# A change to a kernel

A Trainium2 kernel in Tile for eight cores. Each change is traced through the code before it is run; then its result is given, and at the end why.

## The inputs

From the reference program:

~~~python
D_MODEL = 2048
BATCH = 1
SEQ = 256
DEPTH = 2
CHUNK = 64
EPS = 1e-6
D_POOL = D_MODEL // 2
POOL_WINDOWS = (2, 4, 8, 16)
N_POOL_GROUPS = len(POOL_WINDOWS)
POOL_GROUP = D_POOL // N_POOL_GROUPS
D_CONV = D_MODEL // 2
CONV_K = 31
D_AB_IN = D_POOL + 2 * D_CONV
D_SHORT = D_MODEL
SHORT_K = 3
D_FF = 4 * D_MODEL
N_EVEN = (DEPTH + 1) // 2
N_ODD = DEPTH // 2
DEPTH_2 = 1
N_ATT_HEADS = 8
HEAD_DIM = 128
ATT_WIDTH = N_ATT_HEADS * HEAD_DIM
MOBA_BLOCK = 256
MOBA_TOPK = 3
Q_CHUNK = 128
N_SGU_GROUPS = 8
SGU_GROUP_DIM = 128
SGU_WIDTH = N_SGU_GROUPS * SGU_GROUP_DIM
SGU_CHUNK = 128
IN_SPLITS = (ATT_WIDTH, ATT_WIDTH, ATT_WIDTH, ATT_WIDTH,
             SGU_WIDTH, SGU_WIDTH, SGU_WIDTH,
             D_MODEL, D_MODEL)
IN_WIDTH = 4 * ATT_WIDTH + 3 * SGU_WIDTH + 2 * D_MODEL
NEG_INF = -1e30
_drawn_inputs = setup_float32
def setup_float32(seed=0):
    out = dict(first_inputs(seed))
    for name, value in second_inputs(seed + 1).items():
        if name != "x":
            out[name + "_2"] = value
    return out
def setup_float32(seed=0):
    import zlib
    import numpy as np
    out = dict(_drawn_inputs(seed))
    spreads = {}
    factors = {'ffn_pre_g': 2.84,
     'ffn_post_g': 3.299,
     'conv_ln_g': 4.443,
     'conv_ln_b': 5.141,
     'norm_g_2': 8.0,
     'q_norm_g_2': 30.011,
     'k_norm_g_2': 30.722,
     'sgu_norm_g_2': 27.69,
     'b_spatial_2': 5.959}
    for name, (base, spread) in spreads.items():
        noise = np.random.default_rng([zlib.crc32(name.encode()), seed]).standard_normal(out[name].shape)
        drawn = base * np.exp(spread * noise) if base else spread * noise
        out[name] = __import__('jax').numpy.asarray(drawn.astype(out[name].dtype))
    for name, factor in factors.items():
        out[name] = (out[name] * factor).astype(out[name].dtype)
    return out
def setup_inputs():
    return {k: jnp.asarray(v).astype(jnp.bfloat16) for k, v in setup_float32(0).items()}
~~~

## The kernel

This version passes the check below.

~~~python
import numpy as np
import ml_dtypes
from concourse import mybir
import concourse.bass as bass
BF = mybir.dt.bfloat16
F32 = mybir.dt.float32
OP = mybir.AluOpType
ACT = mybir.ActivationFunctionType
AX = mybir.AxisListType
GROUPS = [list(range(8))]
EPS = 1e-6
D = 2048
KT = 16
GELU_C = 0.7978845608028654
SCALE = 128.0 ** -0.5
N_CHUNK_BUFS = 27
def input_shard_spec():
    a8 = ("core_a", "core_b", "hbm")
    return {
        "pool_w": (None, ("core_a", "core_b"), "hbm", None),
        "pool_scale": (None, ("core_a", "core_b")),
        "conv_w": (None, None, a8),
        "conv_b": (None, a8),
        "conv_ln_g": (None, a8),
        "conv_ln_b": (None, a8),
        "sc_conv_w": (None, None, a8),
        "sc_w_out": (None, a8, None),
        "ffn_w1": (None, None, a8),
        "ffn_w2": (None, a8, None),
        "w_spatial_2": (None, a8, None, None),
        "b_spatial_2": (None, a8, None),
        "w_proj_a_2": (None, None, a8),
        "w_proj_b_2": (None, None, a8),
        "w_out_2": (None, None, a8),
    }
def _tables():
    eye = np.eye(128)
    t = np.arange(128)
    causal = np.where(t[None, :] <= t[:, None], 0.0, -1e30)
    tri = (t[:, None] <= t[None, :]).astype(np.float64)
    const = np.concatenate([eye, np.zeros((128, 128)), causal, tri], axis=1)
    bands = []
    for w in (2, 4, 8, 16):
        s = t[:, None]
        d = t[None, :]
        band = ((s <= d) & (s > d - w)).astype(np.float64)
        first = band / np.minimum(d + 1, w) - eye
        later = band / w - eye
        prev = ((s - 128) > d - w).astype(np.float64) / w
        bands.append(np.concatenate([first, later, prev], axis=1))
    bands = np.concatenate([bands[r // 2] for r in range(8)], axis=0)
    return const.astype(ml_dtypes.bfloat16), bands.astype(ml_dtypes.bfloat16)
def kernel(tc, ins, outs):
    nc = tc.nc
    out = outs[0]
    PE, V, S, P = nc.tensor, nc.vector, nc.scalar, nc.gpsimd
    const_np, band_np = _tables()
    const_d = nc.inline_tensor(const_np, name="consts_tbl")
    band_d = nc.inline_tensor(band_np, name="bands_tbl")
    from contextlib import ExitStack
    with ExitStack() as es:
        cp = es.enter_context(tc.sbuf_pool(name="cp", bufs=1))
        wp = es.enter_context(tc.sbuf_pool(name="wp", bufs=N_CHUNK_BUFS))
        ap = es.enter_context(tc.sbuf_pool(name="ap", bufs=1))
        tp = es.enter_context(tc.sbuf_pool(name="tp", bufs=2))
        pm = es.enter_context(tc.psum_pool(name="pm", bufs=5))
        ps = es.enter_context(tc.psum_pool(name="ps", bufs=3))
        E = mybir.EngineType
        es.enter_context(tc.manual_schedule(engines={E.PE, E.Activation, E.DVE, E.Pool}))
        wdmas = []
        def hold(ins_, behind):
            tc.add_manual_dep(
                ins_.ins,
                behind.ins.name,
                mybir.DependencyInfo(mybir.DependencyClass.Sync, mybir.DependencyReason.DATA),
                reason="weight stream order",
            )
        sources = {}
        gates = {
            7: ("st_0",), 11: ("m0_0",), 16: ("m0_1",), 25: ("cm0_1",), 27: ("f0_0",),
            34: ("cf0_0",), 36: ("f0_1",), 40: ("cf0_1",), 41: ("m1_0",), 45: ("cm1_0",), 46: ("m1_1",), 55: ("f1_0",), 64: ("f1_1",),
            68: ("cf1_1",),
        }
        def wload(view_out, view_in):
            ins_ = nc.sync.dma_start(out=view_out, in_=view_in)
            n = len(wdmas)
            depth = 3
            if n >= depth:
                hold(ins_, wdmas[-depth])
            for name in gates.get(n, ()):
                for src in sources[name]:
                    hold(ins_, src)
            wdmas.append(ins_)
        def chunk():
            return wp.tile([128, 2048], BF, name="w")
        def load_rows(src):
            t = chunk()
            wload(t[:], src)
            return t
        def load_parts(src, kt, n):
            t = chunk()
            v = t[:].rearrange("p (k c) -> p k c", k=kt)
            sv = src.rearrange("(k p) c -> p k c", p=128)
            step = kt if n >= 256 else kt // 2
            for k in range(0, kt, step):
                wload(v[:, k : k + step, :], sv[:, k : k + step, :])
                yield v
        def load_cols(src, kt, n):
            return list(load_parts(src, kt, n))[-1]
        def mm(o, l, r, start, stop):
            PE.matmul(o, lhsT=l, rhs=r, start=start, stop=stop)
        evac_flip = [0]
        def copy(o, i):
            evac_flip[0] ^= 1
            if evac_flip[0]:
                return V.tensor_copy(o, i)
            return S.activation(o, i, ACT.Copy)
        def rsqrt(dst, src, scale=1.0):
            S.activation(dst, src, ACT.Ln, bias=eps_t[0 : dst.shape[0], :], scale=scale)
            S.activation(dst, dst, ACT.Exp, scale=-0.5)
        def sigmoid(dst, src):
            V.tensor_scalar(dst, src, -40.0, None, OP.max)
            S.activation(dst, dst, ACT.Exp, scale=-1.0)
            S.activation(dst, dst, ACT.Ln, bias=one_t[0 : dst.shape[0], :])
            S.activation(dst, dst, ACT.Exp, scale=-1.0)
        def warm(n):
            pt = ps.tile([128, 128], F32, name="st")
            for i in range(n):
                mm(pt[:], ones_1[:], ones_1[:], True, True)
        def bcast(col, n=16):
            return col.unsqueeze(2).to_broadcast([128, col.shape[1], n])
        blocks = {}
        def open_block(stream, dsts):
            ctx = tc.collective(replica_groups=GROUPS, shared_outs=dsts, sems=len(dsts), stream=stream)
            blocks[stream] = [ctx.__enter__(), 0, ctx]
        def send(dst, src, stream, name=None, **kw):
            cc, i, ctx = blocks[stream]
            blocks[stream][1] = i + 1
            inc = cc.remote_dma_broadcast_einops(dst, src, remote_sem=cc.sems[i], **kw)
            cc.wait_inc(cc.sems[i], inc, acquire=[dst])
            if i == 0:
                ctx.__exit__(None, None, None)
            if name:
                sources[name] = [P.memset(tp.tile([1, 1], F32, name="tick")[:], 0.0)]
        eps_t = cp.tile([128, 1], F32, name="eps_t")
        V.memset(eps_t[:], EPS)
        one_t = cp.tile([128, 1], F32, name="one_t")
        V.memset(one_t[:], 1.0)
        S.preload_act_table_set("natural_log_exp_and_others")
        cst = cp.tile([128, 512], BF, name="cst")
        ident = cst[:, 0:128]
        mask = cst[:, 128:384]
        tri = cst[:, 384:512]
        S.dma_start(out=cst[:, 0:128], in_=const_d[:, 0:128])
        hT = [ap.tile([128, 8, KT, 16], BF, name=f"hT{h}") for h in range(2)]
        sta = [ap.tile([8, 2, 128], F32, name=f"sta{h}") for h in range(2)]
        snd = [ap.tile([128, 8, KT, 16], BF, name=f"snd{h}") for h in range(2)]
        rcv = [ap.tile([128, 8, KT, 16], BF, name=f"rcv{h}") for h in range(2)]
        xf = [chunk() for h in range(2)]
        nc.sync.dma_start(out=xf[0][:], in_=ins["x"][0, 0:128, :])
        pid = nc.sync.partition_id()
        open_block("in", [sta[0][:], sta[1][:]])
        cw_r = cp.tile([32, 128], BF, name="cw_r")
        V.memset(cw_r[:], 0.0)
        g1r = cp.tile([128, 128], BF, name="g1r")
        g1s = cp.tile([32, 128], BF, name="g1s")
        for n, nm in enumerate(("mix_pre_g", "mix_post_g", "ffn_pre_g", "ffn_post_g")):
            dst = g1s[:] if n == 3 else g1r[32 * n : 32 * n + 32, :]
            S.dma_start(out=dst, in_=ins[nm].rearrange("l (k p) -> (l k) p", p=128))
            if n == 0:
                S.dma_start(out=xf[1][:], in_=ins["x"][0, 128:256, :])
        g2r = cp.tile([32, 128], BF, name="g2r")
        V.memset(g2r[:], 0.0)
        rows = [
            (ins["conv_ln_g"][:, :], 1),
            (ins["conv_ln_b"][:, :], 1),
            (ins["pool_scale"].rearrange("l (k p) -> (l k) p", p=128), 2),
            (ins["norm_g_2"].rearrange("l (k p) -> (l k) p", p=128), 16),
            (ins["sc_conv_w"].rearrange("l s (k p) -> (l s k) p", p=128), 6),
            (ins["q_norm_g_2"][:, :], 1),
            (ins["k_norm_g_2"][:, :], 1),
        ]
        offs = [sum(n for _, n in rows[:i]) for i in range(len(rows))]
        for (src, n), o in zip(rows, offs):
            P.dma_start(out=g2r[o : o + n, :], in_=src)
        C_LG, C_LB, C_PS, C_N2, C_SC, C_Q, C_K = offs
        nc.sync.dma_start(out=cw_r[0:31, :], in_=ins["conv_w"][0, :, :])
        nc.sync.dma_start(out=cw_r[31:32, :], in_=ins["conv_b"][:, :])
        wz = [None] * 3
        wz[2] = load_cols(ins["ab_w_in"][0, :, bass.ds(pid * 128 + 2048, 128)], 16, 128)
        wz[1] = load_cols(ins["ab_w_in"][0, :, bass.ds(pid * 128 + 1024, 128)], 16, 128)
        wz[0] = load_cols(ins["ab_w_in"][0, :, bass.ds(pid * 128, 128)], 16, 128)
        xo = cp.tile([32, D], BF, name="xo")
        bands = cp.tile([128, 3, 128], BF, name="bands")
        nc.sync.dma_start(out=bands[:].rearrange("p a b -> p (a b)"), in_=band_d[bass.ds(pid * 128, 128), :])
        pw = cp.tile([128, 256], BF, name="pw")
        nc.sync.dma_start(out=pw[:], in_=ins["pool_w"][0, 0, :, :])
        wo0 = [load_rows(ins["ab_w_out"][0, bass.ds((pid >> 1) * 256, 128), :])]
        nc.sync.dma_start(out=xo[:], in_=ins["x"][0].rearrange("(h t) d -> h t d", h=2)[:, bass.ds(pid * 16, 16), :])
        ones_d = cp.tile([128, 128], BF, name="ones_d")
        V.memset(ones_d[:], 1.0 / 2048)
        ones_h = cp.tile([128, 128], BF, name="ones_h")
        V.memset(ones_h[:], 1.0 / 128)
        ones_1 = cp.tile([128, 128], BF, name="ones_1")
        V.memset(ones_1[:], 1.0)
        ones_x = cp.tile([128, 128], F32, name="ones_x")
        V.memset(ones_x[:], 1.0 / 2048)
        ones_ln = cp.tile([8, 128], F32, name="ones_ln")
        V.memset(ones_ln[:], 1.0 / 1024)
        G1 = cp.tile([128, 128], F32, name="G1")
        G2 = cp.tile([128, 32], F32, name="G2")
        CW = cp.tile([128, 32], F32, name="CW")
        def load_gains(raw, g, lo, hi):
            n = hi - lo
            pt = ps.tile([128, n], BF, name="st")
            PE.transpose(pt[:], raw[lo:hi, :], cst[lo:hi, lo:hi])
            V.tensor_copy(g[:, lo:hi], pt[:])
        def gain(which, layer):
            return G1[:, 32 * which + 16 * layer : 32 * which + 16 * layer + 16]
        N2 = G2[:, C_N2 : C_N2 + 16]
        def hk(hf, kt):
            return hT[hf][:, :, kt, :]
        xT = [cp.tile([128, KT, 16], F32, name=f"xT{h}") for h in range(2)]
        sxx = [cp.tile([128, 16], F32, name=f"sxx{h}") for h in range(2)]
        def tbc(t):
            return t.unsqueeze(1).to_broadcast([128, KT, 16])
        h0 = [t[:].rearrange("p r k t -> p (r k t)").rearrange("p (k t) -> p k t", k=KT) for t in hT]
        rbc = cp.tile([128, 2, 128], F32, name="rbc")
        sg = cp.tile([128, 2, 128], F32, name="sg")
        s_buf = cp.tile([128, 30 + 256], BF, name="s_buf")
        V.memset(s_buf[:, 0:30], 0.0)
        diag = cp.tile([128, 31, 128], BF, name="diag")
        ssq = [cp.tile([128, 1], F32, name=f"ssq{h}") for h in range(2)]
        def turn_x(hf):
            S.activation(snd[hf][:].rearrange("p r k t -> p (r k t)"), xf[hf][:], ACT.Square, accum_out=ssq[hf][:])
            for q in range(4):
                pt = pm.tile([128, 4, 128], BF, tag="mm", name="xt")
                for i in range(4):
                    j = 4 * q + i
                    PE.transpose(pt[:, i, :], xf[hf][:, 128 * j : 128 * j + 128], ident)
                V.tensor_tensor(h0[hf][:, 4 * q : 4 * q + 4, :], pt[:], bcast(gain(0, 0)[:, 4 * q : 4 * q + 4], 128), OP.mult)
                yield
        def norm_x(hf):
            dg = tp.tile([128, 128], F32, tag="vr", name="dg")
            V.tensor_scalar(dg[:], ident, ssq[hf][:], None, OP.mult)
            yield
            px = ps.tile([128, 128], F32, name="st")
            mm(px[:], ones_x[:], dg[:], True, True)
            rsqrt(rbc[:, hf, :], px[:])
            yield
        def maker(k):
            return P if k % 3 == 2 else S if k % 3 == 1 and k < 24 else V
        def diags(eng, n):
            for k in todo[eng][:n]:
                if eng is S:
                    S.activation(diag[:, k, :], ident, ACT.Copy, scale=CW[:, k : k + 1])
                else:
                    eng.tensor_scalar(diag[:, k, :], ident, CW[:, k : k + 1], None, OP.mult)
            del todo[eng][:n]
        todo = {e: [k for k in range(31) if maker(k) is e] for e in (P, S, V)}
        pvs = {}
        def z0(hf, j, lo=0, hi=KT):
            if (hf, j) not in pvs:
                pvs[hf, j] = pm.tile([128, 128], F32, tag="mm", name="z0")
            for kt in range(lo, hi):
                mm(pvs[hf, j][:], wz[j][:, kt, :], h0[hf][:, kt, :], kt == 0, kt == KT - 1)
        def gate_z(hf):
            V.tensor_tensor(sg[:, hf, :], pvs[hf, 2][:], rbc[:, hf, :], OP.mult)
            V.tensor_scalar(sg[:, hf, :], sg[:, hf, :], -40.0, None, OP.max)
        def gate_s(hf):
            g = sg[:, hf, :]
            S.activation(g, g, ACT.Exp, scale=-1.0)
            yield
            S.activation(g, g, ACT.Ln, bias=one_t[:])
            yield
            S.activation(g, g, ACT.Exp, scale=-1.0)
            yield
        def glu(hf):
            V.tensor_tensor(sg[:, hf, :], sg[:, hf, :], rbc[:, hf, :], OP.mult)
            V.tensor_tensor(s_buf[:, 30 + 128 * hf : 158 + 128 * hf], pvs[hf, 1][:], sg[:, hf, :], OP.mult)
        load_gains(g1r, G1, 0, 32)
        for _ in turn_x(0):
            pass
        load_gains(cw_r, CW, 0, 32)
        diags(P, 31)
        tx, n0, n1 = turn_x(1), norm_x(0), norm_x(1)
        next(n0)
        next(tx)
        next(tx)
        next(n1)
        next(tx)
        next(tx)
        next(n0)
        diags(S, 1)
        z0(0, 2, 0, 8)
        next(n1)
        z0(0, 2, 8, KT)
        gate_z(0)
        diags(S, 1)
        diags(V, 3)
        z0(1, 2)
        gate_z(1)
        gs = (gate_s(0), gate_s(1))
        next(gs[0])
        diags(S, 1)
        next(gs[0])
        next(gs[1])
        diags(V, 2)
        next(gs[0])
        next(gs[1])
        diags(S, 1)
        next(gs[1])
        z0(0, 1, 0, 8)
        z0(1, 1, 0, 8)
        z0(0, 1, 8, KT)
        glu(0)
        diags(V, 4)
        z0(1, 1, 8, KT)
        glu(1)
        diags(S, 31)
        diags(V, 31)
        sq0 = tp.tile([128, KT, 32], BF, tag="pr", name="sq0")
        def own_in():
            pt = ps.tile([128, KT, 32], BF, name="st")
            for kt in range(KT):
                PE.transpose(pt[:, kt, :], xo[:, 128 * kt : 128 * kt + 128], cst[0:32, 0:32])
            S.activation(sq0[:], pt[:], ACT.Square)
            for hf in range(2):
                V.tensor_copy(xT[hf][:], pt[:, :, 16 * hf : 16 * hf + 16])
        def own_sums():
            px = ps.tile([128, 32], F32, name="st")
            for kt in range(KT):
                mm(px[:], ones_d[:], sq0[:, kt, :], kt == 0, kt == KT - 1)
            for hf in range(2):
                V.tensor_copy(sxx[hf][:], px[:, 16 * hf : 16 * hf + 16])
        def evac(hf, q, pt):
            dst = snd[hf][:, :, 4 * q : 4 * q + 4, :].rearrange("p r k t -> p k r t")
            src = pt[:].rearrange("p k (r t) -> p k r t", r=8)
            if q % 2:
                S.activation(dst, src, ACT.Copy)
            else:
                V.tensor_copy(dst, src)
        def proj_out(name, hf, lhs, rhs_list, splits=(), banks=1):
            n = len(rhs_list)
            c = 0
            pts = {}
            def part(q, lo, hi):
                nonlocal c
                if q not in pts:
                    pts[q] = pm.tile([128, 4, 128], F32, name="mm")
                for i in range(4):
                    j = 4 * q + i
                    for k in range(lo, hi):
                        PE.matmul(
                            pts[q][:, i, :],
                            lhsT=lhs[k][:, 128 * j : 128 * j + 128],
                            rhs=rhs_list[k],
                            start=(k == 0 and (i == 0 or hi == n)),
                            stop=k == n - 1,
                            skip_group_check=hi - lo < n,
                        )
                        c += 1
                        if c % 16 == 0:
                            yield
            cuts = [0, *splits, n]
            for lo, hi in zip(cuts[:-2], cuts[1:-1]):
                for q in range(banks):
                    yield from part(q, lo, hi)
                yield "late"
            for q in range(4):
                yield from part(q, cuts[-2] if q < banks else 0, n)
                evac(hf, q, pts[q])
            send(rcv[hf][:], snd[hf][:], f"s{hf}", name, rearrange="R p S k t -> S p R k t")
            yield
        def chain(name, hf, g_post, g_next, pe_sum=False, last=False, lean=False):
            st = {}
            def p1():
                gm = tp.tile([128, KT, 16], F32, name="gm")
                pr = tp.tile([128, KT, 3, 16], BF, name="pr")
                gx = tp.tile([128, KT, 16], F32, name="gx")
                gxp = tp.tile([128, KT, 16], F32, tag="gg", name="gxp")
                V.tensor_tensor(gxp[:], xT[hf][:], bcast(g_post), OP.mult)
                if not lean:
                    V.tensor_tensor(gx[:], xT[hf][:], bcast(g_next), OP.mult)
                if pe_sum:
                    pt = pm.tile([128, KT, 16], F32, tag="mm", name="msum")
                    for r in range(8):
                        mm(pt[:].rearrange("p k t -> p (k t)"), ident, rcv[hf][:, r, :, :].rearrange("p k t -> p (k t)"), r == 0, r == 7)
                    m = pt
                else:
                    m = tp.tile([128, KT, 16], F32, name="m")
                    V.tensor_reduce(
                        m[:].rearrange("p k t -> p (k t)"),
                        rcv[hf][:].rearrange("p r k t -> p (k t) r"),
                        AX.X,
                        OP.add,
                    )
                V.tensor_tensor(gm[:], m[:], bcast(g_post), OP.mult)
                V.tensor_tensor(pr[:, :, 1, :], m[:], gxp[:], OP.mult)
                S.activation(pr[:, :, 2, :], gm[:], ACT.Square)
                S.activation(pr[:, :, 0, :], m[:], ACT.Square)
                st.update(gm=gm, pr=pr, gx=gx)
                if not lean:
                    weigh()
            def weigh():
                gg = tp.tile([128, KT, 16], F32, name="gg")
                V.tensor_tensor(gg[:], st["gm"][:], bcast(g_next), OP.mult)
                st.update(gg=gg)
            def p2():
                pr = st["pr"]
                if lean:
                    V.tensor_tensor(st["gx"][:], xT[hf][:], bcast(g_next), OP.mult)
                    weigh()
                pst = ps.tile([128, 3, 16], F32, name="st")
                for kt in range(KT):
                    mm(pst[:], ones_d[:], pr[:, kt, :, :], kt == 0, kt == KT - 1)
                r1 = tp.tile([128, 16], F32, name="r1")
                a = tp.tile([128, 16], F32, name="a")
                S.activation(a[:], pst[:, 0, :], ACT.Ln, bias=eps_t[:])
                S.activation(r1[:], a[:], ACT.Exp, scale=-0.5)
                S.activation(a[:], a[:], ACT.Exp, scale=-1.0)
                st.update(pst=pst, r1=r1, a=a)
            def p3():
                pst, gx, gg, r1, a = (st[k] for k in ("pst", "gx", "gg", "r1", "a"))
                b = tp.tile([128, 16], F32, name="b")
                r2 = tp.tile([128, 16], F32, name="r2")
                V.scalar_tensor_tensor(b[:], pst[:, 1, :], 2.0, r1[:], OP.mult, OP.mult)
                V.tensor_tensor(a[:], pst[:, 2, :], a[:], OP.mult)
                V.tensor_tensor(gg[:], gg[:], tbc(r1[:]), OP.mult)
                V.tensor_tensor(a[:], a[:], b[:], OP.add)
                V.tensor_tensor(sxx[hf][:], sxx[hf][:], a[:], OP.add)
                rsqrt(r2[:], sxx[hf][:])
                V.tensor_tensor(gg[:], gg[:], gx[:], OP.add)
                st.update(r2=r2)
            def p4():
                gg, r2 = st["gg"], st["r2"]
                hs = tp.tile([128, KT, 16], BF, name="hs")
                V.tensor_tensor(hs[:], gg[:], tbc(r2[:]), OP.mult)
                send(hT[hf][:], hs[:], f"s{hf}", name, repeat="R p k t -> S p R k t")
            def p5():
                gm, r1 = st["gm"], st["r1"]
                V.tensor_tensor(gm[:], gm[:], tbc(r1[:]), OP.mult)
                V.tensor_tensor(xT[hf][:], xT[hf][:], gm[:], OP.add)
                if last:
                    send_x(hf)
            return p1, p2, p3, p4, p5
        def at(pieces, *slots):
            return list(zip(slots, pieces))
        def run(main, inject):
            todo = sorted(inject, key=lambda e: e[0])
            n = 0
            for _ in main:
                n += 1
                while todo and todo[0][0] <= n:
                    todo.pop(0)[1]()
            for _, f in todo:
                f()
        def drain(main):
            for _ in main:
                pass
        u_tok = [ap.tile([128, 128], BF, name=f"ut{h}") for h in range(2)]
        y0 = [ap.tile([128, 3, 128], BF, name=f"y0{h}") for h in range(2)]
        c_sb = [ap.tile([128, 128], F32, name=f"c_sb{h}") for h in range(2)]
        def to_tok(dst, src):
            cm = tp.tile([128, 128], BF, name="cm")
            copy(cm[:], src)
            pt = ps.tile([128, 128], BF, name="st")
            PE.transpose(pt[:], cm[:], ident)
            copy(dst, pt[:])
        def conv(hf):
            pc = pm.tile([128, 128], F32, name="mm")
            for k in range(31):
                mm(pc[:], diag[:, k, :], s_buf[:, 128 * hf + k : 128 * hf + k + 128], k == 0, k == 30)
                if k in (13, 21):
                    yield
            yield
            cc2 = tp.tile([128, 2, 128], BF, name="cc2")
            V.tensor_scalar(c_sb[hf][:], pc[:], CW[:, 31:32], None, OP.add)
            S.activation(cc2[:, 1, :], c_sb[hf][:], ACT.Square)
            V.tensor_copy(cc2[:, 0, :], c_sb[hf][:])
            yield cc2
        def stats(hf, cc2):
            pst = ps.tile([1, 256], F32, name="st")
            mm(pst[:], ones_1[:, 0:1], cc2[:].rearrange("p a b -> p (a b)"), True, True)
            st1 = tp.tile([1, 2, 128], F32, name="st1")
            V.tensor_copy(st1[:].rearrange("p a b -> p (a b)"), pst[:])
            send(sta[hf][:], st1[:], "in", f"st_{hf}", repeat="R p a f -> S (R p) a f")
        cms = {}
        def pool_u(hf):
            cm = tp.tile([128, 128], BF, name="cm")
            V.tensor_tensor(cm[:], pvs[hf, 0][:], rbc[:, hf, :], OP.mult)
            cms[hf] = cm
        def pool_a(hf):
            cm = cms[hf]
            pt = ps.tile([128, 128], BF, name="st")
            PE.transpose(pt[:], cm[:], ident)
            copy(u_tok[hf][:], pt[:])
        def pool_b(hf):
            pp = ps.tile([128, 128], F32, name="st")
            mm(pp[:], u_tok[hf][:], bands[:, hf, :], True, hf == 0)
            if hf == 1:
                mm(pp[:], u_tok[0][:], bands[:, 2, :], False, True)
            po = tp.tile([128, 128], BF, name="po")
            copy(po[:], pp[:])
            cms[hf] = po
        def pool_c(hf):
            px = pm.tile([128, 2, 128], F32, name="mm")
            for j in range(2):
                mm(px[:, j, :], pw[:, 128 * j : 128 * j + 128], cms[hf][:], True, True)
            for j in range(2):
                S.activation(y0[hf][:, j, :], px[:, j, :], ACT.Copy, scale=G2[:, C_PS + j : C_PS + j + 1])
        def ln_out(hf):
            pst = ps.tile([128, 2, 128], F32, name="st")
            mm(pst[:].rearrange("p a b -> p (a b)"), ones_ln[:], sta[hf][:].rearrange("p a b -> p (a b)"), True, True)
            mu = tp.tile([128, 2, 128], F32, name="mu")
            vr = tp.tile([128, 128], F32, name="vr")
            t = tp.tile([128, 128], F32, name="t0")
            S.activation(mu[:, 0, :], pst[:, 0, :], ACT.Square)
            yield
            V.tensor_tensor(vr[:], pst[:, 1, :], mu[:, 0, :], OP.subtract)
            V.tensor_scalar(vr[:], vr[:], 0.0, None, OP.max)
            V.tensor_tensor(t[:], c_sb[hf][:], pst[:, 0, :], OP.subtract)
            rsqrt(vr[:], vr[:])
            yield
            V.scalar_tensor_tensor(t[:], t[:], G2[:, C_LG : C_LG + 1], vr[:], OP.mult, OP.mult)
            th = tp.tile([128, 128], F32, name="th")
            V.tensor_scalar(th[:], t[:], G2[:, C_LB : C_LB + 1], -40.0, OP.add, OP.max)
            yield
            S.activation(th[:], th[:], ACT.Exp, scale=-1.0)
            S.activation(th[:], th[:], ACT.Ln, bias=one_t[:])
            S.activation(th[:], th[:], ACT.Exp, scale=-1.0)
            yield
            V.scalar_tensor_tensor(y0[hf][:, 2, :], t[:], G2[:, C_LB : C_LB + 1], th[:], OP.add, OP.mult)
            yield
        def m0_out(hf):
            return proj_out(f"m0_{hf}", hf, wo0, [y0[hf][:, k, :] for k in range(3)], splits=(2,), banks=4)
        def until_late(main):
            for x in main:
                if x == "late":
                    return
        load_gains(g2r, G2, 0, 32)
        cc0 = conv(0)
        *_, cc0 = cc0
        cc1 = conv(1)
        next(cc1)
        stats(0, cc0)
        z0(0, 0)
        wo0.append(load_rows(ins["ab_w_out"][0, bass.ds((pid >> 1) * 256 + 128, 128), :]))
        wo0.append(load_rows(ins["ab_w_out"][0, bass.ds(pid * 128 + 1024, 128), :]))
        open_block("s0", [rcv[0][:], hT[0][:]])
        pool_u(0)
        next(cc1)
        pool_a(0)
        z0(1, 0)
        pool_u(1)
        pool_b(0)
        ln0 = ln_out(0)
        next(ln0)
        next(cc1)
        pool_c(0)
        next(ln0)
        (cc1,) = cc1
        warm(8)
        main = m0_out(0)
        until_late(main)
        drain(ln0)
        stats(1, cc1)
        drain(main)
        open_block("s1", [rcv[1][:], hT[1][:]])
        pool_a(1)
        ln1 = ln_out(1)
        own_in()
        warm(4)
        pool_b(1)
        next(ln1)
        warm(8)
        for lo in (32, 64):
            load_gains(g1r, G1, lo, lo + 32)
        load_gains(g1s, G1[:, 96:128], 0, 32)
        pool_c(1)
        own_sums()
        next(ln1)
        c_a = chain("cm0_0", 0, gain(1, 0), gain(2, 0), pe_sum=True)
        warm(12)
        c_a[0]()
        next(ln1)
        main = m0_out(1)
        next(main)
        c_a[1]()
        next(ln1)
        until_late(main)
        c_a[2]()
        drain(ln1)
        c_a[3]()
        drain(main)
        c_a[4]()
        warm(12)
        c_b = chain("cm0_1", 1, gain(1, 0), gain(2, 0))
        def ffn_weights(layer):
            w1 = [
                [load_cols(ins["ffn_w1"][layer, 1024 * k : 1024 * k + 1024, 256 * c : 256 * c + 256], 8, 256) for k in range(2)]
                for c in range(4)
            ]
            return w1
        def ffn_weights_2(layer):
            return [load_rows(ins["ffn_w2"][layer, 128 * k : 128 * k + 128, :]) for k in range(8)]
        def ffn(layer, hf, w1, w2, last=False, splits=(6,), banks=1):
            a2 = tp.tile([128, 8, 128], BF, name="a2")
            for q in range(4):
                pt = pm.tile([128, 2, 128], F32, name="mm")
                for i in range(2):
                    for kt in range(KT):
                        wt = w1[q][kt // 8]
                        mm(pt[:, i, :], wt[:, kt % 8, 128 * i : 128 * i + 128], hk(hf, kt), kt == 0, kt == KT - 1)
                    if i == 1:
                        rl = tp.tile([128, 2, 128], F32, name="rl")
                        S.activation(rl[:], pt[:], ACT.Relu)
                        V.tensor_tensor(a2[:, 2 * q : 2 * q + 2, :], rl[:], rl[:], OP.mult)
                    yield
            open_block(f"s{hf}", [rcv[hf][:], hT[hf][:]] + ([xr[hf][:]] if last else []))
            yield from proj_out(f"f{layer}_{hf}", hf, w2, [a2[:, k, :] for k in range(8)], splits=splits, banks=banks)
        w1, w2 = ffn_weights(0), ffn_weights_2(0)
        run(ffn(0, 0, w1, w2, splits=(4, 6), banks=4), at(c_b, 4, 9, 10, 10, 14))
        c_a = chain("cf0_0", 0, gain(3, 0), gain(0, 1))
        run(ffn(0, 1, w1, w2), at(c_a, 3, 9, 10, 10, 13))
        c_b = chain("cf0_1", 1, gain(3, 0), gain(0, 1), pe_sum=True, lean=True)
        s2 = cp.tile([128, 2, 2 + 256], BF, name="s2")
        diag2 = diag[:].rearrange("p a b -> p (a b)")[:, 0 : 6 * 128].rearrange("p (a b) -> p a b", a=6)
        for k in range(6):
            V.tensor_scalar(diag2[:, k, :], ident, G2[:, C_SC + k : C_SC + k + 1], None, OP.mult)
        V.memset(s2[:, :, 0:2], 0.0)
        wsc = [None] * 3
        for b in (1, 2, 0):
            wsc[b] = [
                load_cols(ins["sc_w_in"][0, 1024 * k : 1024 * k + 1024, bass.ds(pid * 256 + 2048 * b, 256)], 8, 256)
                for k in range(2)
            ]
        wo1 = [load_rows(ins["sc_w_out"][0, 128 * k : 128 * k + 128, :]) for k in range(2)]
        def m1(hf):
            pz = {b: pm.tile([128, 2, 128], F32, name="mm") for b in (1, 2)}
            py = [None, None]
            base = 128 * hf
            for b in (1, 2, 0):
                for j in range(2):
                    if b == 0:
                        py[j] = pm.tile([128, 128], F32, tag="mm", name="py")
                    dst = pz[b][:, j, :] if b else py[j][:]
                    for kt in range(KT):
                        mm(dst, wsc[b][kt // 8][:, kt % 8, 128 * j : 128 * j + 128], hk(hf, kt), kt == 0, kt == KT - 1)
                    if b == 0 and j == 0:
                        pc = pm.tile([128, 2, 128], F32, name="mm")
                        for jj in range(2):
                            for k in range(3):
                                mm(pc[:, jj, :], diag2[:, 2 * k + jj, :], s2[:, jj, base + k : base + k + 128], k == 0, k == 2)
                        cv = tp.tile([128, 2, 128], F32, tag="c1", name="cv")
                        S.activation(cv[:], pc[:], ACT.Copy)
                        y1 = tp.tile([128, 2, 128], BF, name="y1")
                        V.tensor_tensor(y1[:, 0, :], py[0][:], cv[:, 0, :], OP.mult)
                    if j == 1 and b == 1:
                        c1 = tp.tile([128, 2, 128], F32, name="c1")
                        S.activation(c1[:], pz[1][:], ACT.Copy)
                    if j == 1 and b == 2:
                        V.tensor_tensor(s2[:, :, 2 + base : 130 + base], pz[2][:], c1[:], OP.mult)
                    if j == 1 and b == 0:
                        V.tensor_tensor(y1[:, 1, :], py[1][:], cv[:, 1, :], OP.mult)
                    yield
            open_block(f"s{hf}", [rcv[hf][:], hT[hf][:]])
            yield
            yield from proj_out(f"m1_{hf}", hf, wo1, [y1[:, k, :] for k in range(2)], splits=(1,), banks=4)
        run(m1(0), at(c_b, 3, 4, 4, 5, 12))
        warm(24)
        c_a = chain("cm1_0", 0, gain(1, 1), gain(2, 1), pe_sum=True, lean=True)
        run(m1(1), at(c_a, 2, 3, 4, 4, 12))
        c_b = chain("cm1_1", 1, gain(1, 1), gain(2, 1))
        xr = [ap.tile([128, 8, 2, 16], BF, name=f"xr{h}") for h in range(2)]
        xc = [ap.tile([128, 2, 128], BF, name=f"xc{h}") for h in range(2)]
        def send_x(hf):
            xbf = tp.tile([128, 8, 2, 16], BF, name="xbf")
            V.tensor_copy(xbf[:].rearrange("p s k t -> p (s k) t"), xT[hf][:])
            send(xr[hf][:], xbf[:], f"s{hf}", rearrange="R p S k t -> S p R k t")
        w1, w2 = ffn_weights(1), ffn_weights_2(1)
        run(ffn(1, 0, w1, w2, True), at(c_b, 3, 9, 10, 10, 13))
        c_a = chain("cf1_0", 0, gain(3, 1), N2, last=True)
        run(ffn(1, 1, w1, w2, True), at(c_a, 3, 9, 10, 10, 13))
        c_b = chain("cf1_1", 1, gain(3, 1), N2, pe_sum=True, last=True)
        wi = ins["w_in_2"][0]
        wh = [load_cols(wi[:, bass.ds(pid * 128 + 1024 * j, 128)], 16, 128) for j in range(7)]
        wg = [
            [load_cols(wi[1024 * k : 1024 * k + 1024, bass.ds(pid * 256 + 7168 + 2048 * b, 256)], 8, 256) for k in range(2)]
            for b in range(2)
        ]
        wpa = load_cols(ins["w_proj_a_2"][0], 8, 256)
        nc.sync.dma_start(out=cst[:, 128:512], in_=const_d[:, 128:512])
        ws_r = cp.tile([128, 128], BF, name="ws_r")
        nc.sync.dma_start(out=ws_r[:], in_=ins["w_spatial_2"][0, 0, :, :])
        bsp = cp.tile([1, 128], BF, name="bsp")
        nc.sync.dma_start(out=bsp[:], in_=ins["b_spatial_2"][0, :, :])
        gsr = cp.tile([128, 128], BF, name="gsr")
        nc.sync.dma_start(out=gsr[:], in_=ins["sgu_norm_g_2"][0:1, :].to_broadcast([128, 128]))
        wsT = cp.tile([128, 128], BF, name="wsT")
        kT = cp.tile([128, 256], BF, name="kT")
        v_tok = [cp.tile([128, 128], BF, name=f"vt{h}") for h in range(2)]
        yab = [chunk()[:].rearrange("p (r a t) -> p r a t", r=8, a=2) for h in range(2)]
        mga = [chunk()[:].rearrange("p (r a t) -> p r a t", r=8, a=2) for h in range(2)]
        oal = [chunk()[:].rearrange("p (r f) -> p r f", r=8) for h in range(2)]
        gate_sb = [ap.tile([128, 4, 128], F32, name=f"gts{h}") for h in range(2)]
        def hyb(hf):
            n = 128 * (hf + 1)
            b = f"s{hf}"
            st = {}
            def chan(dst, j):
                for kt in range(KT):
                    mm(dst, wh[j][:, kt, :], hk(hf, kt), kt == 0, kt == KT - 1)
            def z(bank, *cols):
                def f():
                    if bank not in st:
                        st[bank] = pm.tile([128, 2, 128], F32, tag="mm", name="hz")
                    for i, j in cols:
                        chan(st[bank][:, i, :], j)
                return f
            def gate(g, j):
                def f():
                    if ("pg", g) not in st:
                        st["pg", g] = pm.tile([128, 2, 128], F32, tag="mm", name="pg")
                    for kt in range(KT):
                        mm(st["pg", g][:, j, :], wg[g][kt // 8][:, kt % 8, 128 * j : 128 * j + 128], hk(hf, kt), kt == 0, kt == KT - 1)
                return f
            def gate_in(g):
                return lambda: V.tensor_scalar(gate_sb[hf][:, 2 * g : 2 * g + 2, :], st["pg", g][:], -40.0, None, OP.max)
            def gate_act(g):
                def f():
                    dst = gate_sb[hf][:, 2 * g : 2 * g + 2, :]
                    S.activation(dst, dst, ACT.Exp, scale=-1.0)
                    S.activation(dst, dst, ACT.Ln, bias=one_t[:])
                    S.activation(dst, dst, ACT.Exp, scale=-1.0)
                return f
            def square():
                sq = tp.tile([128, 2, 128], BF, tag="cc2", name="sqk")
                S.activation(sq[:], st["qk"][:], ACT.Square)
                st.update(sq=sq)
            def vcopy():
                cm = tp.tile([128, 128], BF, name="cm")
                V.tensor_copy(cm[:], st["v"][:, 0, :])
                st.update(cm=cm)
            def vturn():
                ptv = ps.tile([128, 128], BF, name="st")
                PE.transpose(ptv[:], st["cm"][:], ident)
                S.activation(v_tok[hf][:], ptv[:], ACT.Copy)
            def norm():
                pst = ps.tile([128, 2, 128], F32, name="st")
                mm(pst[:].rearrange("p a b -> p (a b)"), ones_h[:], st["sq"][:].rearrange("p a b -> p (a b)"), True, True)
                rs = tp.tile([128, 2, 128], F32, tag="mu", name="rsq")
                rsqrt(rs[:], pst[:])
                qT = tp.tile([128, 128], BF, name="qT")
                V.scalar_tensor_tensor(qT[:], st["qk"][:, 0, :], G2[:, C_Q : C_Q + 1], rs[:, 0, :], OP.mult, OP.mult)
                V.scalar_tensor_tensor(kT[:, 128 * hf : 128 * hf + 128], st["qk"][:, 1, :], G2[:, C_K : C_K + 1], rs[:, 1, :], OP.mult, OP.mult)
                st.update(qT=qT)
            def gelu():
                pub = st["uv"]
                ge = tp.tile([128, 2, 128], F32, tag="c1", name="ge")
                S.activation(ge[:], pub[:], ACT.Square)
                V.tensor_scalar(ge[:], ge[:], 2.0 * GELU_C * 0.044715, 2.0 * GELU_C, OP.mult, OP.add)
                V.tensor_tensor(ge[:], ge[:], pub[:], OP.mult)
                V.tensor_scalar(ge[:], ge[:], -40.0, None, OP.max)
                S.activation(ge[:], ge[:], ACT.Exp, scale=-1.0)
                st.update(ge=ge)
            def gelu_b():
                ge = st["ge"]
                S.activation(ge[:], ge[:], ACT.Ln, bias=one_t[:])
                S.activation(ge[:], ge[:], ACT.Exp, scale=-1.0)
            def softmax():
                psc = ps.tile([128, 256], F32, name="st")
                mm(psc[:, 0:n], st["qT"][:], kT[:, 0:n], True, True)
                sc = tp.tile([128, 256], F32, tag="m", name="sc")
                V.tensor_tensor(sc[:, 0:n], psc[:, 0:n], mask[:, 256 - n : 256], OP.add)
                mx = tp.tile([128, 1], F32, name="mx")
                V.tensor_reduce(mx[:], sc[:, 0:n], AX.X, OP.max)
                V.tensor_scalar(mx[:], mx[:], -SCALE, None, OP.mult)
                sm = tp.tile([128, 1], F32, name="sm")
                S.activation(sc[:, 0:n], sc[:, 0:n], ACT.Exp, bias=mx[:], scale=SCALE, accum_out=sm[:])
                st.update(sc=sc, sm=sm)
            def softmax_b():
                sc, sm = st["sc"], st["sm"]
                V.reciprocal(sm[:], sm[:])
                pn = tp.tile([128, 256], BF, tag="hs", name="pn")
                V.tensor_scalar(pn[:, 0:n], sc[:, 0:n], sm[:], None, OP.mult)
                st.update(pn=pn)
            def gates_uv():
                gvc = tp.tile([128, 128], BF, name="gvc")
                V.tensor_tensor(gvc[:], st["uv"][:, 0, :], st["ge"][:, 0, :], OP.mult)
                gu = tp.tile([128, 128], F32, tag="vr", name="gu")
                V.tensor_tensor(gu[:], st["uv"][:, 1, :], st["ge"][:, 1, :], OP.mult)
                st.update(gvc=gvc, gu=gu)
            def sgu():
                gv = ps.tile([128, 128], BF, name="st")
                PE.transpose(gv[:], st["gvc"][:], ident)
                sv = tp.tile([128, 1], F32, name="sv")
                sqv = tp.tile([128, 128], BF, tag="cm", name="sqv")
                vg = tp.tile([128, 128], BF, name="vg")
                S.activation(sqv[:], gv[:], ACT.Square, accum_out=sv[:])
                S.activation(sv[:], sv[:], ACT.Ln, bias=eps_t[:], scale=1.0 / 128)
                S.activation(sv[:], sv[:], ACT.Exp, scale=-0.5)
                st.update(vg=vg, gv=gv, sv=sv)
            def sgu_b():
                V.scalar_tensor_tensor(st["vg"][:], st["gv"][:], st["sv"][:], gsr[:], OP.mult, OP.mult)
            def silu():
                pzz = st["zz"]
                sz = tp.tile([128, 2, 128], F32, tag="gm", name="sz")
                V.tensor_scalar(sz[:], pzz[:], -40.0, None, OP.max)
                S.activation(sz[:], sz[:], ACT.Exp, scale=-1.0)
                S.activation(sz[:], sz[:], ACT.Ln, bias=one_t[:])
                S.activation(sz[:], sz[:], ACT.Exp, scale=-1.0)
                st.update(sz=sz)
            def silu_b():
                sz, gu = st["sz"], st["gu"]
                V.tensor_tensor(sz[:], sz[:], st["zz"][:], OP.mult)
                V.tensor_tensor(gu[:], gu[:], sz[:, 1, :], OP.mult)
            def turn():
                ptp = ps.tile([128, 2, 128], BF, name="st")
                for b in range(hf + 1):
                    PE.transpose(ptp[:, b, :], st["pn"][:, 128 * b : 128 * b + 128], ident)
                pT = tp.tile([128, 2, 128], BF, name="pT")
                V.tensor_copy(pT[:, 0 : hf + 1, :], ptp[:, 0 : hf + 1, :])
                st.update(pT=pT)
            def mix():
                po = ps.tile([128, 128], F32, name="st")
                for k in range(hf + 1):
                    mm(po[:], v_tok[k][:], st["pT"][:, k, :], k == 0, k == hf)
                pmx = ps.tile([128, 128], F32, name="st")
                mm(pmx[:], st["vg"][:], wsT[:], True, False)
                mm(pmx[:], ones_1[0:1, :], bsp[:], False, True)
                yl = tp.tile([128, 2, 128], BF, name="yl")
                V.tensor_tensor(yl[:, 0, :], po[:], st["sz"][:, 0, :], OP.mult)
                V.tensor_tensor(yl[:, 1, :], pmx[:], st["gu"][:], OP.mult)
                send(yab[hf], yl[:], b, repeat="R p a t -> S p R a t")
            return dict(
                q=z("qk", (0, 0)), k=z("qk", (1, 1)), v=z("v", (0, 2)),
                vb=z("uv", (0, 5)), ub=z("uv", (1, 4)), za=z("zz", (0, 3)), zb=z("zz", (1, 6)),
                g0=gate(0, 0), g1=gate(0, 1), g2=gate(1, 0), g3=gate(1, 1), gin0=gate_in(0), gin1=gate_in(1), gact0=gate_act(0), gact1=gate_act(1),
                square=square, norm=norm, vcopy=vcopy, vturn=vturn, gelu=gelu, gelub=gelu_b, uv=gates_uv,
                sgu=sgu, sgub=sgu_b, silu=silu, silub=silu_b, soft=softmax, softb=softmax_b, turn=turn, mix=mix,
            )
        def hyb_merge(hf):
            gy = []
            for b, w in ((0, wpa), (1, wpb)):
                py = pm.tile([128, 2, 128], F32, name="mm")
                for j in range(2):
                    for r in range(8):
                        mm(py[:, j, :], w[:, r, 128 * j : 128 * j + 128], yab[hf][:, r, b, :], r == 0, r == 7)
                g = tp.tile([128, 2, 128], F32, tag="rl", name="gy")
                V.tensor_tensor(g[:], py[:], gate_sb[hf][:, 2 * b : 2 * b + 2, :], OP.mult)
                gy.append(g)
            mg = tp.tile([128, 2, 128], BF, tag="y1", name="mg")
            V.tensor_tensor(mg[:], gy[0][:], gy[1][:], OP.add)
            send(mga[hf], mg[:], f"s{hf}", repeat="R p a t -> S p R a t")
        def hyb_out(hf):
            V.tensor_copy(xc[hf][:].rearrange("p k (r t) -> p k r t", r=8), xr[hf][:].rearrange("p r k t -> p k r t"))
            n = 1 + hf
            w = 256 // n
            ob = tp.tile([128, 256], BF, tag="xbf", name="ob")
            for c in range(n):
                pt = pm.tile([128, w], F32, name="mm")
                lo = c * w
                for kt in range(KT):
                    mm(pt[:], mga[hf][:, kt // 2, kt % 2, :], wo2[kt // 8][:, kt % 8, lo : lo + w], kt == 0, False)
                for j in range(w // 128):
                    mm(pt[:, 128 * j : 128 * j + 128], xc[hf][:, lo // 128 + j, :], ident, False, j == w // 128 - 1)
                V.tensor_copy(ob[:, lo : lo + w], pt[:])
                send(oal[hf][:, :, lo : lo + w], ob[:, lo : lo + w], f"s{hf}", f"oal_{hf}", repeat="R p f -> S p R f")
        def store(hf):
            ins_ = nc.sync.dma_start(out=out[0, 128 * hf : 128 * hf + 128, :], in_=oal[hf].rearrange("p r f -> p (r f)"))
            hold(ins_, sources["oal_1"][0])
        def play(pieces, names):
            for nm in names.split():
                pieces[nm]()
        open_block("s0", [yab[0], mga[0], oal[0]])
        ptw = ps.tile([128, 128], BF, name="st")
        PE.transpose(ptw[:], ws_r[:], ident)
        V.tensor_tensor(wsT[:], ptw[:], tri, OP.mult)
        ha = hyb(0)
        play(ha, "q k square vb")
        c_b[0]()
        play(ha, "norm ub v vcopy")
        for f in c_b[1:4]:
            f()
        wpb = load_cols(ins["w_proj_b_2"][0], 8, 256)
        wo2 = [load_cols(ins["w_out_2"][0, 1024 * k : 1024 * k + 1024, :], 8, 256) for k in range(2)]
        play(ha, "gelu za gelub soft vturn zb silu softb uv g0 g1 g2 g3")
        play(ha, "gin0 gin1")
        c_b[4]()
        hb = hyb(1)
        play(hb, "q k square")
        play(ha, "sgu turn silub sgub")
        play(hb, "vb norm ub gelu")
        play(ha, "mix")
        open_block("s1", [yab[1], mga[1], oal[1][:, :, 0:128], oal[1][:, :, 128:256]])
        play(hb, "za gelub soft zb silu softb v vcopy uv g0 vturn sgu turn silub sgub g1 mix")
        play(ha, "gact0 gact1")
        play(hb, "gin0 gact0")
        hyb_merge(0)
        play(hb, "g2 g3 gin1 gact1")
        hyb_merge(1)
        hyb_out(0)
        warm(12)
        hyb_out(1)
        store(0)
        store(1)
~~~

## The check

Each version is built for the chip and then run in the instruction-level simulator with its race detector on. The run must end, and the outputs must be finite and agree with the reference within bounds. A version can fail by a data race, a semaphore race, a deadlock, NaN or inf, wrong values, a read of memory that it has not written, or a refusal by the build. The simulator fills memory that was never written with NaN and refuses most reads of bytes that still belong to an earlier tile. Tile gives a tile its slot at its first write; tiles of one tag take their slots in the order in which the code first writes them, while other ready work may be reordered; a deadlock over slots is found when the kernel is built. The race detector takes semaphore waits and drains, with what follows from them, as order. Queue order serves between TensorE's matmuls and transposes, except in the row-tile case below; on another engine it does not order a compute instruction's write after an earlier compute instruction's read, whatever the distance. It also counts as data races, when nothing orders them, two engines on one PSUM bank and 32-partition quadrant, reads included; two matmuls from different row tiles of one tiling mode into one bank and quadrant; and two Pool instructions in which different Q7 cores both read or both write the same 16 partitions, the cores being counted from each operand's start partition. A wait on an engine's compute instruction covers its earlier compute instructions. Most reads of SBUF or PSUM bytes last written under another tensor's name are refused, padding included.

## Change 1, to the kernel above

~~~diff
--- before.py
+++ after.py
@@ -77,7 +77,7 @@
             )
         sources = {}
         gates = {
-            7: ("st_0",), 11: ("m0_0",), 16: ("m0_1",), 25: ("cm0_1",), 27: ("f0_0",),
+            7: ("st_0",), 11: ("st_1",), 12: ("m0_0",), 16: ("cm0_0",), 25: ("cm0_1",), 27: ("f0_0",),
             34: ("cf0_0",), 36: ("f0_1",), 40: ("cf0_1",), 41: ("m1_0",), 45: ("cm1_0",), 46: ("m1_1",), 55: ("f1_0",), 64: ("f1_1",),
             68: ("cf1_1",),
         }
@@ -539,11 +539,16 @@
                 if x == "late":
                     return
         load_gains(g2r, G2, 0, 32)
+        pt = ps.tile([128, 96], BF, name="st")
+        for n in range(3):
+            src, lo = (g1s, 0) if n == 2 else (g1r, 32 * n + 32)
+            PE.transpose(pt[:, 32 * n : 32 * n + 32], src[lo : lo + 32, :], cst[lo : lo + 32, lo : lo + 32])
         cc0 = conv(0)
         *_, cc0 = cc0
         cc1 = conv(1)
         next(cc1)
         stats(0, cc0)
+        V.tensor_copy(G1[:, 32:128], pt[:])
         z0(0, 0)
         wo0.append(load_rows(ins["ab_w_out"][0, bass.ds((pid >> 1) * 256 + 128, 128), :]))
         wo0.append(load_rows(ins["ab_w_out"][0, bass.ds(pid * 128 + 1024, 128), :]))
@@ -574,9 +579,6 @@
         pool_b(1)
         next(ln1)
         warm(8)
-        for lo in (32, 64):
-            load_gains(g1r, G1, lo, lo + 32)
-        load_gains(g1s, G1[:, 96:128], 0, 32)
         pool_c(1)
         own_sums()
         next(ln1)
~~~

### Trace

1. The hunks, in order.
 - `gates`: entry 11 becomes `("st_1",)`, 12 is new with `("m0_0",)`, and 16 changes from `m0_1` to `cm0_0`. These are holds on weight DMAs on the sync queue.
 - After `load_gains(g2r, G2, 0, 32)`: one new `ps` tile `pt` [128, 96] BF, tag `st`, filled by three PE transposes from `g1r[32:64]`, `g1r[64:96]` and `g1s[0:32]` into columns 0:32, 32:64 and 64:96.
 - After `stats(0, cc0)`: `V.tensor_copy(G1[:, 32:128], pt[:])`.
 - Near `pool_c(1)`: the three `load_gains` calls for G1 columns 32:64, 64:96 and 96:128 go away.

2. Gate numbering. Each `wz` load has n=128, so `step = kt // 2` gives two DMAs: indices 0 to 5. `wo0[0]` is 6, `wo0[1]` is 7, `wo0[2]` is 8. The eight `ffn_w1` loads have n=256 and are one DMA each: 9 to 16. Then `ffn_w2` is 17 to 24. Is each name in `sources` when looked up? Indices 11, 12 and 16 are reached in `ffn_weights(0)`, after `stats(1, cc1)`, `drain(main)` of `m0_out(0)` and `c_a[3]()` have run, so `st_1`, `m0_0` and `cm0_0` all exist. There is no KeyError.

3. Can the new holds make a cycle? The ticks of `st_1`, `m0_0` and `cm0_0` come from Pool memsets behind sends whose loaded inputs, `wz`, `wo0`, bands and gains among them, all come at index 8 or earlier or outside the stream. None needs DMA 9 or later. Chunk slots: 2 for `xf`, 3 `wz`, 3 `wo0`, 8 `w1` and 8 `w2` make 24 of 27, so no slot wait arises there. Dropping `m0_1` at 16 only loosens pacing; data dependencies on the tiles remain with Tile.

4. Slots for `pt`. Pool `ps` has 3 buffers. The g2r tile precedes it; `stats(0)` takes the next `st` tile while `pt` is still unread. The copy out of `pt` follows `stats(0)` on V with no reliance on a later `st` tile. Three slots cover g2r, `pt` and the stats tile, so the build finds no deadlock. Size is 96 x 2 = 192 bytes, inside one 2 KiB bank.

5. Values. Columns 0:32 of `pt` hold `g1r[32:64]` and go to G1 32:64; columns 32:64 go to 64:96; columns 64:96 hold `g1s` and go to 96:128. That equals the removed layout. The identity blocks `cst[lo:lo+32, lo:lo+32]` lie in the loaded `cst[:, 0:128]`. Each transpose writes 32 bf16 columns at a 64-byte offset, an even, aligned run, so the pairwise word rule does no harm. Each clears `has_written` bits but not data, and nothing accumulates. First G1 use beyond column 32 is `gain(1, 0)` in `c_a[0]()`, after the copy on V.

6. PSUM bank and row tiles. What are the row positions of the three transposes? The operands start at SBUF partitions 32, 64 and 0, with 32 rows each. The Trainium skill's tensor engine page says the row position follows where the operands start, so they are three row tiles of a 32-row mode. Each output is [128, 32] on partitions 0 to 127: all four quadrants of the one bank of `pt`. The columns are disjoint, but the skill's PSUM page says different row tiles may not access one bank at the same time, and software must order them.

7. Does anything order them? The loop issues `PE.transpose` three times in a row on PE. The reads are DMA-filled `g1r`, `g1s` and `cst`; waits for those say nothing about completion of the previous transpose. No V or S instruction reads `pt` between them, since the sole reader is `V.tensor_copy(G1[:, 32:128], pt[:])` after the third. Tile gives two TensorE instructions in one tile only queue order, and queue order does not serve across row tiles. So transpose 0 (rows 32–63) and transpose 1 (rows 64–95) meet unordered, as do 1 and 2 (rows 0–31).

8. Was this covered before? Each `load_gains` call drew its own `ps` tile, so rows 32, 64 and 0 wrote three separate tiles, and a bank reused among them had been read by `V.tensor_copy` first. Packing them into one tile removes that separation.

9. Other neighbours. `V.tensor_copy(G1[:, 32:128], pt[:])` waits on the last transpose, so V against PE on that bank is ordered. The removed calls took with them their own PE-to-V waits.

10. Weighing. Gates, slots, layout and read order close. The three row-tile transposes into one bank and the same quadrants stand unordered on every schedule, and are met early, before any output. The forecast is a PSUM data race reported by the detector.

Verdict before the run: it fails with a data race (chance of passing: 5 in 100).

### Result

The version failed with a data race.

~~~text
concourse.bass_interp.WorkerRaceCondition: Worker process crashed during simulation: 1 (exit code 1), 2 (exit code 1), 3 (exit code 1), 4 (exit code 1), 5 (exit code 1), 6 (exit code 1), 7 (exit code 1), 8 (exit code 1)
Worker 1 raised bass_rust.PsumBankConflict: PSUM bank conflict (core 0): PE WRITE(st_389) and the earlier PE WRITE(st_389) both use PSUM bank 6, partitions 0-31, and nothing orders them: the earlier instruction is PE instruction #202 and engine PE is only synchronized with PE instructions through #69. PSUM collision: two Tensor Engine matmuls from different row tiles (stationary operands at SBUF partitions 32 and 64, tiling mode 32x128) write the same PSUM bank quadrant (partitions 0-127 and 0-127) without ordering. The PE array runs different row tiles of one tiling mode concurrently; on trn2 [cut]
Prior Instruction I-390 :  PE Matmult wait:S[Activation_88]>=3 out=[dt.bfloat16@st_389_set:[[96, 128], [1, 32]]] in=[dt.bfloat16@cst_119_set+16416:[[512, 32], [1, 32]], dt.bfloat16@g1r_139_set+4096:[[128, 32], [1, 128]]] start_tensor_calc=True stop_tensor_calc=True is_transpose=True tile_size=(32, 128) tile_position=(32, 0) ldweights=False  layer=timed_kernel
Current Instruction I-391 :  PE Matmult out=[dt.bfloat16@st_389_set+32:[[96, 128], [1, 32]]] in=[dt.bfloat16@cst_119_set+32832:[[512, 32], [1, 32]], dt.bfloat16@g1r_139_set+8192:[[128, 32], [1, 128]]] start_tensor_calc=True stop_tensor_calc=True is_transpose=True tile_size=(32, 128) tile_position=(64, 0) ldweights=False  layer=timed_kernel
Prior Instruction Traceback:
File "kernel.py", line 545, in kernel
PE.transpose(pt[:, 32 * n : 32 * n + 32], src[lo : lo + 32, :], cst[lo : lo + 32, lo : lo + 32])
F
~~~

## Trying a fix

Steps 6 to 8 found this fault: I-390 and I-391, stationary operands at SBUF partitions 32 and 64, both write st_389 in bank 6, and PE is synchronized with itself only through #69. The printed message is cut. Each row tile needs its own live bank.

~~~diff
--- before.py
+++ after.py
@@ -540,14 +540,17 @@
                     return
         load_gains(g2r, G2, 0, 32)
-        pt = ps.tile([128, 96], BF, name="st")
+        gts = []
         for n in range(3):
             src, lo = (g1s, 0) if n == 2 else (g1r, 32 * n + 32)
-            PE.transpose(pt[:, 32 * n : 32 * n + 32], src[lo : lo + 32, :], cst[lo : lo + 32, lo : lo + 32])
+            pt = ps.tile([128, 32], BF, name="st")
+            PE.transpose(pt[:], src[lo : lo + 32, :], cst[lo : lo + 32, lo : lo + 32])
+            gts.append(pt)
         cc0 = conv(0)
         *_, cc0 = cc0
         cc1 = conv(1)
         next(cc1)
+        for n in range(3):
+            V.tensor_copy(G1[:, 32 * n + 32 : 32 * n + 64], gts[n][:])
         stats(0, cc0)
-        V.tensor_copy(G1[:, 32:128], pt[:])
         z0(0, 0)
         wo0.append(load_rows(ins["ab_w_out"][0, bass.ds((pid >> 1) * 256 + 128, 128), :]))
~~~

Three live tiles of tag st put the row tiles in three banks, and each bank is reused only after its copy on V. They fill all 3 buffers of ps, so the copies must precede stats(0), whose own tile needs a slot; left behind it they would deadlock. Both conv calls draw from pm, so no fourth st tile comes between. G1 receives the same columns as before. The remaining risk is a fault in the changed gates that the race hid, which seems small. Chance of passing: 90 in 100.

The patched version passed the check.

The run confirms that three `st` tiles are enough and that the changed `gates` pass with them; it was not run on a chip. The patch cures the fault, giving up the single copy after `stats(0, cc0)`. "Each row tile needs its own live bank": an ordering beyond the PE queue would also do. "the copies must precede stats(0)": one copy before it would free the slot that its tile needs.

## Why change 1 failed

The PSUM page of the Trainium skill decides the case: different row tiles may not write one bank at the same time, and software must order them; disjoint columns do not help. Before the change a separate tile per `load_gains` call protected these lines. A chip is exposed too: that page measures error 1004 from 4 fp32 columns per matmul, silently wrong sums at 1-2. Neither version here was run on a chip.

The trace in hindsight. The forecast was right, and steps 6 and 7 decided it. Recounted: DMA indices 6, 7, 8 for `wo0`, 9 to 16 for `w1`, 17 to 24 for `w2`; chunks 2 + 3 + 3 + 8 + 8 = 24 of 27; `pt` 96 x 2 = 192 bytes. The patched version keeps the `gates` edit and leaves the three later `load_gains` calls out, so its pass bears out steps 2 and 3 and the early transposes under the check. It does not test step 4: it holds three `st` tiles where the failing version held one, and its copies come before `stats(0, cc0)`. The failing version itself bears that step out: it was built and ran in the simulator up to the race, and a deadlock over slots is found when the kernel is built.

To carry over. When several PE transposes or matmuls of fewer than 128 rows are packed into one PSUM tile, compare the start partitions of their SBUF operands: different row tiles of one tiling mode writing one bank and quadrant need an ordering beyond the PE queue, even for disjoint columns.
